# A change to a kernel

A Trainium2 kernel in Tile. Each change is traced through the code before it is run; then its result is given, and at the end why.

## The inputs

From the reference program:

~~~python
D_MODEL = 1024
BATCH = 1
SEQ = 256
DEPTH = 2
HEAD_DIM = 64
A_GROUPS = 4
A_CHUNK = 128
A_GROUP_DIM = 128
A_WIDTH = A_GROUPS * A_GROUP_DIM
B_PATTERNS = ((128, 1), (512, 4), (2048, 16))
B_GROUPS = len(B_PATTERNS)
B_HEADS_PER_GROUP = 4
B_WIDTH = B_GROUPS * B_HEADS_PER_GROUP * HEAD_DIM
B_OUT = B_HEADS_PER_GROUP * HEAD_DIM
B_QBLOCK = 128
C_HEADS = 8
C_WIDTH = C_HEADS * HEAD_DIM
C_QBLOCK = 128
N_BRANCH = 3
SPLIT_A = 2 * A_WIDTH
SPLIT_B = SPLIT_A + 3 * B_WIDTH
SPLIT_C = SPLIT_B + 3 * C_WIDTH
IN_COLS = SPLIT_C + N_BRANCH * D_MODEL
D_FF = 2816
EPS = 1e-6
kernel_name = "hybrid_gated_gmlp_dilated_stickbreaking_block"
_first_inputs = setup_inputs
_narrow_inputs = setup_inputs
~~~

The reference program's inputs, by name, type and shape:

~~~text
x: float32 [1, 256, 1024]
ffn1_pre_g: float32 [2, 1024]
ffn1_wi: float32 [2, 1024, 5632]
ffn1_wo: float32 [2, 2816, 1024]
ffn1_post_g: float32 [2, 1024]
mix_pre_g: float32 [2, 1024]
w_in: float32 [2, 1024, 7936]
a_ln_g: float32 [2, 512]
a_ln_b: float32 [2, 512]
a_ws: float32 [2, 4, 128, 128]
a_bs: float32 [2, 4, 128]
w_pa: float32 [2, 512, 1024]
w_pb: float32 [2, 256, 1024]
w_pc: float32 [2, 512, 1024]
w_o: float32 [2, 1024, 1024]
mix_post_g: float32 [2, 1024]
ffn2_pre_g: float32 [2, 1024]
ffn2_wi: float32 [2, 1024, 5632]
ffn2_wo: float32 [2, 2816, 1024]
ffn2_post_g: float32 [2, 1024]
~~~

## The kernel

This version passes the check below.

~~~python
import numpy as np
import heapq
import concourse.bass as bass
import concourse.tile as tile
from concourse import mybir
from concourse._compat import with_exitstack
from concourse.masks import make_identity
F32 = mybir.dt.float32
F32R = mybir.dt.float32r
AF = mybir.ActivationFunctionType
ALU = mybir.AluOpType
P = 128
DM = 1024
SEQ = 256
DEPTH = 2
DFF = 2816
NT = 2
KD = 8
NCH = DFF // 256
HD = 64
EPS = 1e-6
NEG = -1.0e30
UNITS = 106
NOSYNC = mybir.DependencyInfo(mybir.DependencyClass.NoSync, mybir.DependencyReason.DATA)
HF = (slice(0, 512), slice(512, 1024))
def f32(ap):
    return ap.bitcast(F32)
class Flag:
    on = False
class Clock:
    def __init__(self):
        self.now, self.ev, self.n, self.busy = 0.0, [], 0, False
    def start(self, co, delay=0.0):
        self.n += 1
        heapq.heappush(self.ev, (self.now + delay, self.n, co))
    def tick(self):
        if self.busy:
            return
        self.busy = True
        while self.ev and self.ev[0][0] <= self.now:
            co = heapq.heappop(self.ev)[2]
            try:
                self.start(co, next(co))
            except StopIteration:
                pass
        self.busy = False
    def pe(self, us):
        self.now += us
        self.tick()
    def until(self, cond):
        while not cond():
            assert self.ev
            self.now = max(self.now, self.ev[0][0])
            self.tick()
@with_exitstack
def trunk(ctx, tc, x, wpk, gains, lnp, wst, bst, consts, out, depth=DEPTH):
    nc = tc.nc
    V, S, G, T = nc.vector, nc.scalar, nc.gpsimd, nc.tensor
    ck = Clock()
    cp = ctx.enter_context(tc.tile_pool(name="cp", bufs=1))
    rp = ctx.enter_context(tc.tile_pool(name="rp", bufs=2))
    sp = ctx.enter_context(tc.tile_pool(name="sp", bufs=4))
    psc = ctx.enter_context(tc.tile_pool(name="psc", bufs=2, space=bass.MemoryType.PSUM))
    pmm = ctx.enter_context(tc.tile_pool(name="pmm", bufs=2, space=bass.MemoryType.PSUM))
    ptr = ctx.enter_context(tc.tile_pool(name="ptr", bufs=2, space=bass.MemoryType.PSUM))
    cnt = [0]
    def nm(s):
        cnt[0] += 1
        return f"{s}_{cnt[0]}"
    def sc_tile(n):
        return psc.tile([P, 2, 512], F32, tag="sc", name=nm(n))
    def tr_tile(n):
        return ptr.tile([P, 512], F32, tag="tr", name=nm(n))
    def w3_tile(n):
        return sp.tile([P, 768], F32, tag="w3", name=nm(n), bufs=4)
    NU = UNITS * depth
    RING = 8
    raws, halves, place = {}, {}, {}
    st_ = {"dma": 0, "pos": 0, "ring": 0, "free": RING}
    def dma_to(n):
        while st_["dma"] < min(n, NU):
            u = st_["dma"]
            t = rp.tile([P, 2048], F32, tag="raw", name=f"raw{u}", bufs=2)
            nc.sync.dma_start(t, wpk[u])
            raws[u] = t
            st_["dma"] += 1
    def splitter():
        for u in range(NU):
            dma_to(u + 2)
            halves[u] = []
            for q in range(2):
                gate = place.get(u)
                while st_["free"] <= 0 if gate is None else not gate.on:
                    yield 0.2
                    gate = place.get(u)
                if gate is not None:
                    h = sp.tile([P, 1024], F32R, tag="q4", name=f"hi{u}_{q}", bufs=9)
                    lo = sp.tile([P, 1024], F32R, tag="q4", name=f"lo{u}_{q}", bufs=9)
                else:
                    st_["free"] -= 1
                    h = rp.tile([P, 1024], F32R, tag="hi", name=f"hi{u}_{q}", bufs=RING)
                    lo = rp.tile([P, 1024], F32R, tag="lo", name=f"lo{u}_{q}", bufs=RING)
                r = raws[u][:, 1024 * q:1024 * q + 1024]
                S.copy(h, r)
                V.tensor_sub(lo, r, f32(h))
                halves[u].append((h, lo))
                yield 1.2
    def wcols(u, c, n):
        h, lo = halves[u][c // 1024]
        c %= 1024
        return h[:, c:c + n], lo[:, c:c + n]
    def take(n):
        u0 = st_["pos"]
        st_["pos"] += n
        return list(range(u0, u0 + n))
    def have(u, q):
        ck.until(lambda: u in halves and len(halves[u]) > q)
    def release(u):
        if u not in place:
            st_["free"] += 1
    ident = cp.tile([P, P], F32, tag="ident", name="ident")
    make_identity(nc, ident)
    mh = cp.tile([P, 1], F32, tag="mh", name="mh")
    G.memset(mh, -0.5)
    xs = [cp.tile([P, DM], F32, tag=f"x{tt}", name=f"x{tt}") for tt in range(NT)]
    gl = {}
    def gain(i):
        if i not in gl and i < 6 * depth:
            t = sp.tile([P, DM], F32, tag="gain", name=f"gain{i}", bufs=2)
            (G if i else nc.sync).dma_start(t, gains[i:i + 1, :].broadcast_to([P, DM]))
            gl[i] = t
        return gl.get(i)
    nc.sync.dma_start(xs[0], x[0:P, :])
    gain(0)
    dma_to(1)
    nc.sync.dma_start(xs[1], x[P:SEQ, :])
    dma_to(2)
    gain(1)
    cst = cp.tile([P, 1792], F32, tag="cst", name="cst")
    G.dma_start(cst, consts)
    mB = [cst[:, 768:1152], cst[:, 0:768]]
    nU = cst[:, 1152:1280]
    nO = cst[:, 1280:1408]
    mC = cst[:, 1408:1792]
    hh = cp.tile([P, NT, KD, P], F32R, tag="hh", name="hh")
    hl = cp.tile([P, NT, KD, P], F32R, tag="hl", name="hl")
    hready = [None, None]
    lastpow = [None]
    def rstd_of(s0, s1, mul=1.0):
        r = sp.tile([P, 2], F32, tag="st", name=nm("rs"), bufs=8)
        e = EPS / (mul * mul)
        if s1 is None:
            i = G.tensor_scalar(r[:, 0:1], s0, e, None, op0=ALU.add)
        else:
            i = G.tensor_scalar(r[:, 0:1], s0, s1, e, op0=ALU.add, op1=ALU.add)
        if lastpow[0] is not None:
            tc.add_manual_dep(i.ins, lastpow[0].ins.name, NOSYNC, reason="Pool order")
        lastpow[0] = G.tensor_tensor(r[:, 1:2], r[:, 0:1], mh, op=ALU.pow)
        return r[:, 1:2]
    def hilo(h_out, l_out, src):
        S.copy(h_out, src)
        V.tensor_sub(l_out, src, f32(h_out))
    def to_T(src, tt, k0, n, h_dst, l_dst):
        tr = tr_tile("tr")
        for k in range(n):
            T.transpose(tr[:, k * P:(k + 1) * P], src[:, k * P:(k + 1) * P], ident)
        ck.pe(0.108 * n)
        v = tr[:, 0:n * P].rearrange("p (k t) -> p k t", t=P)
        hilo(h_dst[:, tt, k0:k0 + n, :], l_dst[:, tt, k0:k0 + n, :], v)
    def prenorm(tt, gi, flag, st=None):
        xn = sp.tile([P, DM], F32, tag="xn", name=nm("xn"), bufs=2)
        st = sp.tile([P, 2], F32, tag="ss", name=nm("ss"), bufs=4)
        for i, h in enumerate(HF):
            S.activation(xn[:, h], xs[tt][:, h], AF.Square, scale=DM ** -0.5, accum_out=st[:, i:i + 1])
            if i == 0:
                yield 1.2
        r = rstd_of(st[:, 0:1], st[:, 1:2])
        yield 1.9
        for h in HF:
            V.scalar_tensor_tensor(xn[:, h], xs[tt][:, h], r, gain(gi)[:, h], op0=ALU.mult, op1=ALU.mult)
        yield 1.0
        for i, h in enumerate(HF):
            to_T(xn[:, h], tt, 4 * i, 4, hh, hl)
            yield 0.7
        flag.on = True
    def post_sq(acc, yn, st, i, mul):
        S.activation(yn[:, HF[i]], acc[:, i, :], AF.Square, scale=DM ** -0.5 / mul, accum_out=st[:, i:i + 1])
    def chain(tt, gi, acc, yn, st, mul, nxt):
        post_sq(acc, yn, st, 1, mul)
        r = rstd_of(st[:, 0:1], st[:, 1:2], mul)
        yield 1.7
        for i, h in enumerate(HF):
            V.scalar_tensor_tensor(yn[:, h], acc[:, i, :], r, gain(gi)[:, h], op0=ALU.mult, op1=ALU.mult)
            V.tensor_add(xs[tt][:, h], xs[tt][:, h], yn[:, h])
            if nxt is None:
                nc.sync.dma_start(out[tt * P:(tt + 1) * P, h], xs[tt][:, h])
            yield 1.2
        if nxt is not None:
            f = Flag()
            hready[tt] = f
            yield from prenorm(tt, nxt, f)
    def mm3(o, ah, al, bh, bl, first, stop, n=512):
        T.matmul(o, ah, bh, start=first, stop=False)
        T.matmul(o, ah, bl, start=False, stop=False)
        T.matmul(o, al, bh, start=False, stop=stop)
        ck.pe(3 * (n / 2400 + 0.003))
    def chunk512(us, tt, rel):
        ck.until(lambda: hready[tt].on)
        ps = pmm.tile([P, 512], F32, tag="mm", name=nm("mm"))
        for k in range(KD):
            u = us[k // 4]
            have(u, k % 4 // 2)
            h, l = wcols(u, (k % 4) * 512, 512)
            mm3(ps, hh[:, tt, k, :], hl[:, tt, k, :], h, l, k == 0, k == KD - 1)
            if rel and k % 2:
                release(u)
        return ps
    def kunit(acc, unit, ah, al, tt, k0, ks, ktot, rel, half_done=None):
        order = [(k, hf) for hf in range(2) for k in range(2)] if half_done else \
                [(k, hf) for k in range(2) for hf in range(2)]
        for i, (k, hf) in enumerate(order):
            have(unit, k)
            h, l = wcols(unit, k * 1024 + hf * 512, 512)
            mm3(acc[:, hf, :], ah[:, tt, k0 + k, :], al[:, tt, k0 + k, :], h, l,
                ks + k == 0, ks + k == ktot - 1)
            if half_done and i == 1:
                half_done()
            if rel and (i in (2, 3) if half_done else i % 2):
                release(unit)
    def finish(tt, gi, acc, unit, ah, al, k0, ks, ktot, rel, mul, nxt):
        yn = sp.tile([P, DM], F32, tag="xn", name=nm("yn"), bufs=2)
        st = sp.tile([P, 2], F32, tag="ss", name=nm("ss"), bufs=4)
        kunit(acc, unit, ah, al, tt, k0, ks, ktot, rel, lambda: post_sq(acc, yn, st, 0, mul))
        ck.start(chain(tt, gi, acc, yn, st, mul, nxt), 0.2)
        ck.tick()
    def ffn(gi, nxt, first_gate):
        acc = [None, None]
        gT, gf = {}, {}
        always = Flag()
        always.on = True
        if first_gate is not None:
            place[st_["pos"]] = first_gate
        place[st_["pos"] + 32] = always
        def wi(us, j, tt, rel):
            ps = chunk512(us, tt, rel)
            if tt == 0:
                t = sp.tile([P, 2, NT, 2, P], F32R, tag="t4", name=nm("gT"), bufs=5)
                gT[j] = (t[:, 0], t[:, 1])
            f = gf[j, tt] = Flag()
            def co():
                sg = w3_tile("sg")
                S.activation(sg[:, 0:256], ps[:, 0:256], AF.Silu)
                V.tensor_mul(sg[:, 0:256], ps[:, 256:512], sg[:, 0:256])
                yield 2.0
                to_T(sg, tt, 0, 2, *gT[j])
                yield 1.0
                f.on = True
            ck.start(co(), 0.2)
        def wo(unit, j, tt, rel):
            ck.until(lambda: gf[j, tt].on)
            if acc[tt] is None:
                acc[tt] = sc_tile("acc")
            if j == NCH - 1:
                finish(tt, gi + 1, acc[tt], unit, *gT[j], 0, 2 * j, 2 * NCH, rel, 0.5, nxt)
            else:
                kunit(acc[tt], unit, *gT[j], tt, 0, 2 * j, 2 * NCH, rel)
        ua, ub = take(2), take(2)
        wi(ua, 0, 0, False)
        wi(ub, 1, 0, False)
        wi(ua, 0, 1, True)
        wi(ub, 1, 1, True)
        for j in range(2, NCH - 1):
            uo = take(1)[0]
            wo(uo, j - 2, 0, False)
            wo(uo, j - 2, 1, True)
            us = take(2)
            wi(us, j, 0, False)
            wi(us, j, 1, True)
        us, uo = take(2), take(3)
        for tt in range(NT):
            wi(us, NCH - 1, tt, tt == 1)
            for i in range(3):
                wo(uo[i], NCH - 3 + i, tt, tt == 1)
    def mixer(l, gi, nxt):
        def big(n):
            return sp.tile([P, 1024], F32, tag="q4", name=nm(n), bufs=9)
        ln = sp.tile([P, 2, 512], F32, tag="t4", name=nm("ln"), bufs=5)
        for i in range(2):
            G.dma_start(ln[:, i, :], lnp[l, i:i + 1, :].broadcast_to([P, 512]))
        ws = sp.tile([P, 4, P], F32, tag="ws", name=nm("ws"), bufs=1)
        G.dma_start(ws, wst[l].rearrange("p (g t) -> p g t", g=4))
        G.affine_select(out=ws, in_=ws, pattern=[[0, 4], [1, P]], compare_op=ALU.is_ge,
                        fill=0.0, base=0, channel_multiplier=-1)
        bs = sp.tile([P, 4], F32, tag="bs", name=nm("bs"), bufs=1)
        G.dma_start(bs, bst[l])
        def yt(n):
            return tuple(sp.tile([P, NT, n, P], F32R, tag="t4", name=nm("yT"), bufs=5) for _ in range(2))
        yT = {"A": yt(4)}
        t = sp.tile([P, 2, NT, 2, P], F32R, tag="t4", name=nm("yT"), bufs=5)
        yT["B"] = (t[:, 0], t[:, 1])
        yT["C"] = yt(4)
        u_ = big("u").rearrange("p (t c) -> p t c", t=2)
        v_ = big("v").rearrange("p (t c) -> p t c", t=2)
        yA = [Flag(), Flag()]
        last_gelu = [None]
        def branchA(tt, ps):
            last_gelu[0] = S.activation(v_[:, tt, :], ps, AF.Gelu_apprx_tanh)
            yield 1.0
            v = v_[:, tt, :]
            st = sp.tile([P, 8], F32, tag="bn", name=nm("bn"), bufs=2)
            V.bn_stats(st[:, 0:6], v)
            V.bn_aggr(st[:, 6:8], st[:, 0:6])
            r = rstd_of(st[:, 7:8], None)
            yield 2.2
            V.tensor_scalar(v, v, st[:, 6:7], r, op0=ALU.subtract, op1=ALU.mult)
            V.tensor_mul(v, v, ln[:, 0, :])
            V.tensor_add(v, v, ln[:, 1, :])
            yield 3.0
            tr = tr_tile("sv")
            for g in range(4):
                T.matmul(tr[:, g * P:(g + 1) * P], ws[:, g, :], v[:, g * P:(g + 1) * P],
                         start=True, stop=True)
            ck.pe(0.87)
            yield 0.2
            for g in range(4):
                sl = slice(g * P, (g + 1) * P)
                V.scalar_tensor_tensor(u_[:, tt, sl], tr[:, sl], bs[:, g:g + 1], u_[:, tt, sl],
                                       op0=ALU.add, op1=ALU.mult)
            yield 3.0
            to_T(u_[:, tt, :], tt, 0, 4, *yT["A"])
            yA[tt].on = True
        ua, ub = take(2), take(2)
        for tt in range(NT):
            ps = chunk512(ua, tt, tt == 1)
            S.activation(u_[:, tt, :], ps, AF.Gelu_apprx_tanh)
            ps = chunk512(ub, tt, tt == 1)
            ck.start(branchA(tt, ps), 0.2)
        def qk(us, qscale):
            ps = sc_tile("qk")
            for cb in range(4):
                o = ps[:, cb // 2, (cb % 2) * 256:(cb % 2) * 256 + 256].rearrange("p (t c) -> p t c", t=2)
                for k in range(KD):
                    have(us[k // 4], k % 4 // 2)
                    h, lo = wcols(us[k // 4], (k % 4) * 512 + cb * P, P)
                    mm3(o, h, lo, hh[:, :, k, :], hl[:, :, k, :], k == 0, k == KD - 1, 256)
                    if cb == 3 and k % 2:
                        release(us[k // 4])
                if cb == 1:
                    t = big("qk").rearrange("p (c t) -> p c t", c=4)
                    q = ps[:, 0, :].rearrange("p (c t) -> p c t", c=2)
                    if qscale == 1.0:
                        V.tensor_copy(t[:, 0:2, :], q)
                    else:
                        V.tensor_scalar(t[:, 0:2, :], q, qscale, None, op0=ALU.mult)
            S.copy(t[:, 2:4, :], ps[:, 1, :].rearrange("p (c t) -> p c t", c=2))
            return t
        qkB = [qk(take(2), 1.0) for _ in range(3)]
        ck.until(lambda: last_gelu[0] is not None)
        pre = S.preload_act_table_set("natural_log_exp_and_others")
        tc.add_manual_dep(pre.ins, last_gelu[0].ins.name, NOSYNC, reason="table order")
        vB = sp.tile([P, NT, 768], F32, tag="vB", name=nm("vB"), bufs=1)
        us = take(2)
        for tt in range(NT):
            S.copy(vB[:, tt, 0:512], chunk512(us, tt, tt == 1))
        u = take(1)[0]
        for tt in range(NT):
            ps = pmm.tile([P, 512], F32, tag="mm", name=nm("mmv"))
            for k in range(KD):
                have(u, k // 4)
                h, lo = wcols(u, k * 256, 256)
                mm3(ps[:, 0:256], hh[:, tt, k, :], hl[:, tt, k, :], h, lo, k == 0, k == KD - 1, 256)
                if tt == 1 and k % 4 == 3:
                    release(u)
            S.copy(vB[:, tt, 512:768], ps[:, 0:256])
        acts = []
        def act(*a, **k):
            i = S.activation(*a, **k)
            if not acts:
                tc.add_manual_dep(i.ins, pre.ins.name, NOSYNC, reason="table order")
            acts.append(i)
        doneB, doneC = Flag(), Flag()
        def softmax(sc, w, tt):
            p = w3_tile("pB")[:, 0:w]
            st = sp.tile([P, 4], F32, tag="stB", name=nm("stB"), bufs=4)
            V.tensor_tensor_reduce(out=p, in0=sc[:, 0:w], in1=mB[tt], scale=HD ** -0.5, scalar=NEG,
                                   op0=ALU.add, op1=ALU.max, accum_out=st[:, 0:1])
            G.tensor_scalar(st[:, 1:2], st[:, 0:1], -1.0, None, op0=ALU.mult)
            yield 0.4 + w * 0.00105
            act(p, p, AF.Exp, bias=st[:, 1:2], accum_out=st[:, 2:3])
            yield 0.5 + w * 0.00085
            V.reciprocal(st[:, 3:4], st[:, 2:3])
            V.tensor_scalar(p, p, st[:, 3:4], None, op0=ALU.mult)
            yield 0.4 + w * 0.0006
            return p
        def transp3(p, step, dst, on_act):
            tr = tr_tile("trB")
            for g in range(3):
                T.transpose(tr[:, g * P:(g + 1) * P], p[:, g * step:g * step + P], ident)
            ck.pe(0.33)
            src = tr[:, 0:384].rearrange("p (g t) -> p g t", g=3)
            if on_act:
                S.copy(dst, src)
            else:
                V.tensor_copy(dst, src)
        def branchB():
            for i in range(4):
                r0, pr = 64 * (i % 2), i // 2
                rs = slice(r0, r0 + 64)
                s0 = tr_tile("s0B")
                for g in range(3):
                    T.matmul(s0[:, g * P:g * P + P], qkB[g][rs, pr, 0:P], qkB[g][rs, 2 + pr, 0:P],
                             start=True, stop=True)
                ck.pe(0.66)
                s1 = sc_tile("s1B").rearrange("p b c -> p (b c)")
                for g in range(3):
                    T.matmul(s1[:, g * 256:g * 256 + 256], qkB[g][rs, pr, P:256], qkB[g][rs, 2 + pr, :],
                             start=True, stop=True)
                ck.pe(1.3)
                p0 = yield from softmax(s0, 384, 0)
                pa = w3_tile("paB").rearrange("p (g t) -> p g t", g=3)
                transp3(p0, P, pa[:, :, 0:P], True)
                p1 = yield from softmax(s1, 768, 1)
                pb = w3_tile("pbB")[:, 0:384].rearrange("p (g t) -> p g t", g=3)
                transp3(p1, 256, pa[:, :, P:256], True)
                transp3(p1[:, P:], 256, pb, False)
                yield 1.0
                av = tr_tile("avB")[rs, 0:256]
                for g in range(3):
                    c = (g * 4 + i) * HD
                    T.matmul(av, vB[:, 0, c:c + HD], pa[:, g, :], start=g == 0, stop=False)
                for g in range(3):
                    c = (g * 4 + i) * HD
                    T.matmul(av[:, P:256], vB[:, 1, c:c + HD], pb[:, g, :], start=False, stop=g == 2)
                ck.pe(1.95)
                hilo(yT["B"][0][rs, :, pr, :], yT["B"][1][rs, :, pr, :],
                     av.rearrange("p (t c) -> p t c", t=2))
                yield 1.0
            doneB.on = True
        def branchC():
            for hp in range(4):
                qt, pp = qkC[hp // 2], hp % 2
                zp = sc_tile("z")
                for r in range(2):
                    rs = slice(64 * r, 64 * r + 64)
                    T.matmul(zp[:, r, 0:256], qt[rs, 2 + pp, 0:P], qt[rs, pp, :], start=True, stop=True)
                    T.matmul(zp[:, r, 256:384], qt[rs, 2 + pp, P:256], qt[rs, pp, P:256],
                             start=True, stop=True)
                ck.pe(1.3)
                yield 0.2
                z = sp.tile([P, 768], F32, tag="xn", name=nm("zC"), bufs=2).rearrange("p (r c) -> p r c", r=2)
                e = sp.tile([P, 768], F32, tag="xn", name=nm("eC"), bufs=2).rearrange("p (r c) -> p r c", r=2)
                V.tensor_add(z, zp[:, :, 0:384], mC.unsqueeze(1).broadcast_to([P, 2, 384]))
                yield 1.1
                act(e, z, AF.Abs)
                yield 0.8
                act(e, e, AF.Exp, scale=-1.0)
                yield 0.8
                act(e, e, AF.Ln, bias=1.0)
                yield 1.2
                V.scalar_tensor_tensor(e, z, 0.0, e, op0=ALU.max, op1=ALU.add)
                yield 1.2
                cu = sc_tile("cu")
                for r in range(2):
                    T.matmul(cu[:, r, 0:256], nU, e[:, r, 0:256], start=True, stop=False)
                    T.matmul(cu[:, r, P:256], nO, e[:, r, 256:384], start=False, stop=True)
                    T.matmul(cu[:, r, 256:384], nU, e[:, r, 256:384], start=True, stop=True)
                ck.pe(1.74)
                yield 0.2
                V.tensor_add(z, cu[:, :, 0:384], z)
                yield 1.1
                act(e, z, AF.Exp)
                yield 1.2
                av = tr_tile("avC")
                for r in range(2):
                    rs = slice(64 * r, 64 * r + 64)
                    c = slice((2 * hp + r) * HD, (2 * hp + r + 1) * HD)
                    T.matmul(av[rs, 0:256], vC[:, 0, c], e[:, r, 0:256], start=True, stop=False)
                    T.matmul(av[rs, P:256], vC[:, 1, c], e[:, r, 256:384], start=False, stop=True)
                ck.pe(1.3)
                hilo(yT["C"][0][:, :, hp, :], yT["C"][1][:, :, hp, :],
                     av[:, 0:256].rearrange("p (t c) -> p t c", t=2))
                yield 0.5
            doneC.on = True
        qkC = [qk(take(2), HD ** -0.5) for _ in range(2)]
        ck.start(branchB(), 1.0)
        vC = big("vC").rearrange("p (t c) -> p t c", t=2)
        us = take(2)
        for tt in range(NT):
            S.copy(vC[:, tt, :], chunk512(us, tt, tt == 1))
        ck.start(branchC(), 1.0)
        gt = []
        for c in range(6):
            us = take(2)
            t = big("gate").rearrange("p (t c) -> p t c", t=2)
            for tt in range(NT):
                ps = chunk512(us, tt, tt == 1)
                if tt:
                    S.copy(t[:, tt, :], ps)
                else:
                    V.tensor_copy(t[:, tt, :], ps)
            gt.append(t)
        ck.until(lambda: doneB.on and doneC.on and yA[0].on and yA[1].on)
        for c in range(6):
            i = S.activation(gt[c], gt[c], AF.Sigmoid)
            tc.add_manual_dep(i.ins, acts[-1].ins.name, NOSYNC, reason="table order")
        m = [big("mg"), big("mg")]
        place_ok = Flag()
        place[st_["pos"] + 9] = place_ok
        def mT(tt, f):
            yield 1.4
            for i in range(2):
                to_T(m[tt][:, HF[i]], tt, 4 * i, 4, hh, hl)
                yield 1.2
            f.on = True
        for bi, (b, n) in enumerate((("A", 2), ("B", 1), ("C", 2))):
            us = take(n)
            for tt in range(NT):
                acc = sc_tile("pj")
                def merge(hf):
                    g = gt[2 * bi + hf][:, tt, :]
                    o = m[tt][:, HF[hf]]
                    if bi == 0:
                        V.tensor_mul(o, acc[:, hf, :], g)
                    else:
                        V.tensor_mul(g, acc[:, hf, :], g)
                        V.tensor_add(o, o, g)
                for j, u in enumerate(us):
                    kunit(acc, u, *yT[b], tt, 2 * j, 2 * j, 2 * n, tt == 1,
                          (lambda: merge(0)) if j == n - 1 else None)
                merge(1)
                if bi == 2:
                    f = Flag()
                    hready[tt] = f
                    ck.start(mT(tt, f), 0.5)
            if bi == 1:
                place_ok.on = True
        us = take(4)
        for tt in range(NT):
            f = hready[tt]
            ck.until(lambda: f.on)
            acc = sc_tile("wo")
            for j in range(3):
                kunit(acc, us[j], hh, hl, tt, 2 * j, 2 * j, KD, tt == 1)
            finish(tt, gi + 1, acc, us[3], hh, hl, 6, 6, KD, tt == 1, 1.0, nxt)
        return place_ok
    ck.start(splitter(), 7.0)
    for tt in range(NT):
        hready[tt] = Flag()
        ck.start(prenorm(tt, 0, hready[tt]), 4.0 + 4 * tt)
    for l in range(depth):
        b = 6 * l
        ffn(b, b + 2, None)
        gain(b + 3)
        mixer(l, b + 2, b + 4)
        gain(b + 5)
        ffn(b + 4, b + 6 if l + 1 < depth else None, None)
        if l + 1 < depth:
            gain(b + 7)
    while ck.ev:
        ck.until(lambda: not ck.ev)
def pack(inp):
    units = []
    def put_cols(w):
        for q in range(2):
            units.append(w[512 * q:512 * q + 512].reshape(4, P, 512).transpose(1, 0, 2).reshape(P, 2048))
    def put_rows(w):
        for q in range(w.shape[0] // 256):
            units.append(w[256 * q:256 * q + 256].reshape(2, P, 1024).transpose(1, 0, 2).reshape(P, 2048))
    def ffn(wi, wo):
        def c(j):
            put_cols(np.concatenate([wi[:, 256 * j:256 * j + 256], wi[:, DFF + 256 * j:DFF + 256 * j + 256]], 1))
        def o(j):
            put_rows(wo[256 * j:256 * j + 256])
        c(0)
        c(1)
        for j in range(2, NCH - 1):
            o(j - 2)
            c(j)
        c(NCH - 1)
        for j in range(NCH - 3, NCH):
            o(j)
    for l in range(DEPTH):
        ffn(inp["ffn1_wi"][l], inp["ffn1_wo"][l])
        w = inp["w_in"][l]
        put_cols(w[:, 0:512])
        put_cols(w[:, 512:1024])
        q, k, v = 1024, 1024 + 768, 1024 + 1536
        for g in range(3):
            put_cols(np.concatenate([w[:, q + 256 * g:q + 256 * g + 256], w[:, k + 256 * g:k + 256 * g + 256]], 1))
        put_cols(w[:, v:v + 512])
        units.append(w[:, v + 512:v + 768].reshape(8, P, 256).transpose(1, 0, 2).reshape(P, 2048))
        q, k, v = 3328, 3328 + 512, 3328 + 1024
        for g in range(2):
            put_cols(np.concatenate([w[:, q + 256 * g:q + 256 * g + 256], w[:, k + 256 * g:k + 256 * g + 256]], 1))
        put_cols(w[:, v:v + 512])
        for c in range(6):
            put_cols(w[:, 4864 + 512 * c:4864 + 512 * c + 512])
        put_rows(inp["w_pa"][l])
        put_rows(inp["w_pb"][l])
        put_rows(inp["w_pc"][l])
        put_rows(inp["w_o"][l])
        ffn(inp["ffn2_wi"][l], inp["ffn2_wo"][l])
    assert len(units) == UNITS * DEPTH
    return np.ascontiguousarray(np.stack(units))
def const_block():
    t = np.arange(P)[:, None]
    c = np.zeros((P, 1792), np.float32)
    for tt, o in ((1, 0), (0, 768)):
        n = (tt + 1) * P
        s = np.arange(n)[None, :]
        d = t + tt * P - s
        ok = [(d >= 0) & (d <= 128), (d >= 0) & (d % 4 == 0), (d >= 0) & (d % 16 == 0)]
        c[:, o:o + 3 * n] = np.where(np.concatenate(ok, 1), 0.0, NEG)
    j = np.arange(P)[None, :]
    c[:, 1152:1280] = np.where(t >= j, -1.0, 0.0)
    c[:, 1280:1408] = -1.0
    c[:, 1408:1536] = np.where(t < j, 0.0, NEG)
    c[:, 1664:1792] = c[:, 1408:1536]
    return c
def kernel(**inputs):
    import concourse.bacc as bacc
    from concourse.bass_utils import run_bass_kernel_spmd
    inp = {k: np.asarray(v) for k, v in inputs.items()}
    gains = np.stack([inp[n][l] for l in range(DEPTH) for n in
                      ("ffn1_pre_g", "ffn1_post_g", "mix_pre_g", "mix_post_g", "ffn2_pre_g", "ffn2_post_g")])
    arrays = {
        "x": np.ascontiguousarray(inp["x"].reshape(SEQ, DM)),
        "wpk": pack(inp),
        "gains": np.ascontiguousarray(gains),
        "lnp": np.ascontiguousarray(np.stack([inp["a_ln_g"], inp["a_ln_b"]], 1)),
        "wst": np.ascontiguousarray(inp["a_ws"].transpose(0, 3, 1, 2).reshape(DEPTH, P, 512)),
        "bst": np.ascontiguousarray(inp["a_bs"].transpose(0, 2, 1)),
        "consts": const_block(),
    }
    nc = bacc.Bacc("TRN2", target_bir_lowering=False, num_devices=1)
    args = [nc.dram_tensor(n, a.shape, F32, kind="ExternalInput").ap() for n, a in arrays.items()]
    out = nc.dram_tensor("out", (SEQ, DM), F32, kind="ExternalOutput").ap()
    with tile.TileContext(nc) as tc:
        trunk(tc, *args, out)
    r = run_bass_kernel_spmd(nc, [arrays], core_ids=[0])
    return r.results[0]["out"].reshape(1, SEQ, DM)
~~~

## The check

Each version is built for the chip and then run in the instruction-level simulator with its race detector on. The run must end, and the outputs must be finite and agree with the reference within bounds. A version can fail by a data race, a semaphore race, a deadlock, NaN or inf, wrong values, a read of memory that it has not written, or a refusal by the build. The simulator fills memory that was never written with NaN and refuses most reads of bytes that still belong to an earlier tile. Tile gives a tile its slot at its first write; tiles of one tag take their slots in the order in which the code first writes them, while other ready work may be reordered; a deadlock over slots is found when the kernel is built.

## Change 1, to the kernel above

~~~diff
--- before.py
+++ after.py
@@ -25,6 +25,7 @@
 HF = (slice(0, 512), slice(512, 1024))
 def f32(ap):
     return ap.bitcast(F32)
+MANUAL = lambda ET: {ET.PE}
 class Flag:
     on = False
 class Clock:
@@ -60,7 +61,7 @@
     cp = ctx.enter_context(tc.tile_pool(name="cp", bufs=1))
     rp = ctx.enter_context(tc.tile_pool(name="rp", bufs=2))
     sp = ctx.enter_context(tc.tile_pool(name="sp", bufs=4))
-    psc = ctx.enter_context(tc.tile_pool(name="psc", bufs=2, space=bass.MemoryType.PSUM))
+    psc = ctx.enter_context(tc.tile_pool(name="psc", bufs=4, space=bass.MemoryType.PSUM))
     pmm = ctx.enter_context(tc.tile_pool(name="pmm", bufs=2, space=bass.MemoryType.PSUM))
     ptr = ctx.enter_context(tc.tile_pool(name="ptr", bufs=2, space=bass.MemoryType.PSUM))
     cnt = [0]
@@ -68,7 +69,7 @@
         cnt[0] += 1
         return f"{s}_{cnt[0]}"
     def sc_tile(n):
-        return psc.tile([P, 2, 512], F32, tag="sc", name=nm(n))
+        return psc.tile([P, 512], F32, tag="sc", name=nm(n))
     def tr_tile(n):
         return ptr.tile([P, 512], F32, tag="tr", name=nm(n))
     def w3_tile(n):
@@ -184,13 +185,13 @@
             yield 0.7
         flag.on = True
     def post_sq(acc, yn, st, i, mul):
-        S.activation(yn[:, HF[i]], acc[:, i, :], AF.Square, scale=DM ** -0.5 / mul, accum_out=st[:, i:i + 1])
+        S.activation(yn[:, HF[i]], acc[i], AF.Square, scale=DM ** -0.5 / mul, accum_out=st[:, i:i + 1])
     def chain(tt, gi, acc, yn, st, mul, nxt):
         post_sq(acc, yn, st, 1, mul)
         r = rstd_of(st[:, 0:1], st[:, 1:2], mul)
         yield 1.7
         for i, h in enumerate(HF):
-            V.scalar_tensor_tensor(yn[:, h], acc[:, i, :], r, gain(gi)[:, h], op0=ALU.mult, op1=ALU.mult)
+            V.scalar_tensor_tensor(yn[:, h], acc[i], r, gain(gi)[:, h], op0=ALU.mult, op1=ALU.mult)
             V.tensor_add(xs[tt][:, h], xs[tt][:, h], yn[:, h])
             if nxt is None:
                 nc.sync.dma_start(out[tt * P:(tt + 1) * P, h], xs[tt][:, h])
@@ -221,7 +222,7 @@
         for i, (k, hf) in enumerate(order):
             have(unit, k)
             h, l = wcols(unit, k * 1024 + hf * 512, 512)
-            mm3(acc[:, hf, :], ah[:, tt, k0 + k, :], al[:, tt, k0 + k, :], h, l,
+            mm3(acc[hf], ah[:, tt, k0 + k, :], al[:, tt, k0 + k, :], h, l,
                 ks + k == 0, ks + k == ktot - 1)
             if half_done and i == 1:
                 half_done()
@@ -259,7 +260,7 @@
         def wo(unit, j, tt, rel):
             ck.until(lambda: gf[j, tt].on)
             if acc[tt] is None:
-                acc[tt] = sc_tile("acc")
+                acc[tt] = [sc_tile("acc"), sc_tile("acc")]
             if j == NCH - 1:
                 finish(tt, gi + 1, acc[tt], unit, *gT[j], 0, 2 * j, 2 * NCH, rel, 0.5, nxt)
             else:
@@ -336,23 +337,24 @@
             ps = chunk512(ub, tt, tt == 1)
             ck.start(branchA(tt, ps), 0.2)
         def qk(us, qscale):
-            ps = sc_tile("qk")
-            for cb in range(4):
-                o = ps[:, cb // 2, (cb % 2) * 256:(cb % 2) * 256 + 256].rearrange("p (t c) -> p t c", t=2)
-                for k in range(KD):
-                    have(us[k // 4], k % 4 // 2)
-                    h, lo = wcols(us[k // 4], (k % 4) * 512 + cb * P, P)
-                    mm3(o, h, lo, hh[:, :, k, :], hl[:, :, k, :], k == 0, k == KD - 1, 256)
-                    if cb == 3 and k % 2:
-                        release(us[k // 4])
-                if cb == 1:
-                    t = big("qk").rearrange("p (c t) -> p c t", c=4)
-                    q = ps[:, 0, :].rearrange("p (c t) -> p c t", c=2)
-                    if qscale == 1.0:
-                        V.tensor_copy(t[:, 0:2, :], q)
-                    else:
-                        V.tensor_scalar(t[:, 0:2, :], q, qscale, None, op0=ALU.mult)
-            S.copy(t[:, 2:4, :], ps[:, 1, :].rearrange("p (c t) -> p c t", c=2))
+            t = big("qk").rearrange("p (c t) -> p c t", c=4)
+            for half in range(2):
+                ps = sc_tile("qk")
+                for cb in (2 * half, 2 * half + 1):
+                    o = ps[:, (cb % 2) * 256:(cb % 2) * 256 + 256].rearrange("p (t c) -> p t c", t=2)
+                    for k in range(KD):
+                        have(us[k // 4], k % 4 // 2)
+                        h, lo = wcols(us[k // 4], (k % 4) * 512 + cb * P, P)
+                        mm3(o, h, lo, hh[:, :, k, :], hl[:, :, k, :], k == 0, k == KD - 1, 256)
+                        if cb == 3 and k % 2:
+                            release(us[k // 4])
+                q = ps.rearrange("p (c t) -> p c t", c=2)
+                if half:
+                    S.copy(t[:, 2:4, :], q)
+                elif qscale == 1.0:
+                    V.tensor_copy(t[:, 0:2, :], q)
+                else:
+                    V.tensor_scalar(t[:, 0:2, :], q, qscale, None, op0=ALU.mult)
             return t
         qkB = [qk(take(2), 1.0) for _ in range(3)]
         ck.until(lambda: last_gelu[0] is not None)
@@ -379,17 +381,24 @@
                 tc.add_manual_dep(i.ins, pre.ins.name, NOSYNC, reason="table order")
             acts.append(i)
         doneB, doneC = Flag(), Flag()
-        def softmax(sc, w, tt):
+        def softmax(scs, tt):
+            w = 384 * (tt + 1)
             p = w3_tile("pB")[:, 0:w]
-            st = sp.tile([P, 4], F32, tag="stB", name=nm("stB"), bufs=4)
-            V.tensor_tensor_reduce(out=p, in0=sc[:, 0:w], in1=mB[tt], scale=HD ** -0.5, scalar=NEG,
-                                   op0=ALU.add, op1=ALU.max, accum_out=st[:, 0:1])
-            G.tensor_scalar(st[:, 1:2], st[:, 0:1], -1.0, None, op0=ALU.mult)
-            yield 0.4 + w * 0.00105
-            act(p, p, AF.Exp, bias=st[:, 1:2], accum_out=st[:, 2:3])
+            st = sp.tile([P, 5], F32, tag="stB", name=nm("stB"), bufs=4)
+            c = 0
+            for i, sc in enumerate(scs):
+                n = sc.shape[-1]
+                V.tensor_tensor_reduce(out=p[:, c:c + n], in0=sc, in1=mB[tt][:, c:c + n], scale=HD ** -0.5,
+                                       scalar=st[:, 0:1] if i else NEG, op0=ALU.add, op1=ALU.max,
+                                       accum_out=st[:, i:i + 1])
+                c += n
+            i = len(scs) - 1
+            G.tensor_scalar(st[:, 2:3], st[:, i:i + 1], -1.0, None, op0=ALU.mult)
+            yield 0.5 + w * 0.00105
+            act(p, p, AF.Exp, bias=st[:, 2:3], accum_out=st[:, 3:4])
             yield 0.5 + w * 0.00085
-            V.reciprocal(st[:, 3:4], st[:, 2:3])
-            V.tensor_scalar(p, p, st[:, 3:4], None, op0=ALU.mult)
+            V.reciprocal(st[:, 4:5], st[:, 3:4])
+            V.tensor_scalar(p, p, st[:, 4:5], None, op0=ALU.mult)
             yield 0.4 + w * 0.0006
             return p
         def transp3(p, step, dst, on_act):
@@ -411,15 +420,15 @@
                     T.matmul(s0[:, g * P:g * P + P], qkB[g][rs, pr, 0:P], qkB[g][rs, 2 + pr, 0:P],
                              start=True, stop=True)
                 ck.pe(0.66)
-                s1 = sc_tile("s1B").rearrange("p b c -> p (b c)")
+                s1 = [sc_tile("s1B"), sc_tile("s1B")[:, 0:256]]
                 for g in range(3):
-                    T.matmul(s1[:, g * 256:g * 256 + 256], qkB[g][rs, pr, P:256], qkB[g][rs, 2 + pr, :],
+                    T.matmul(s1[g // 2][:, g % 2 * 256:g % 2 * 256 + 256], qkB[g][rs, pr, P:256], qkB[g][rs, 2 + pr, :],
                              start=True, stop=True)
                 ck.pe(1.3)
-                p0 = yield from softmax(s0, 384, 0)
+                p0 = yield from softmax([s0[:, 0:384]], 0)
                 pa = w3_tile("paB").rearrange("p (g t) -> p g t", g=3)
                 transp3(p0, P, pa[:, :, 0:P], True)
-                p1 = yield from softmax(s1, 768, 1)
+                p1 = yield from softmax(s1, 1)
                 pb = w3_tile("pbB")[:, 0:384].rearrange("p (g t) -> p g t", g=3)
                 transp3(p1, 256, pa[:, :, P:256], True)
                 transp3(p1[:, P:], 256, pb, False)
@@ -439,17 +448,18 @@
         def branchC():
             for hp in range(4):
                 qt, pp = qkC[hp // 2], hp % 2
-                zp = sc_tile("z")
+                zp = [sc_tile("z"), sc_tile("z")]
                 for r in range(2):
                     rs = slice(64 * r, 64 * r + 64)
-                    T.matmul(zp[:, r, 0:256], qt[rs, 2 + pp, 0:P], qt[rs, pp, :], start=True, stop=True)
-                    T.matmul(zp[:, r, 256:384], qt[rs, 2 + pp, P:256], qt[rs, pp, P:256],
+                    T.matmul(zp[r][:, 0:256], qt[rs, 2 + pp, 0:P], qt[rs, pp, :], start=True, stop=True)
+                    T.matmul(zp[r][:, 256:384], qt[rs, 2 + pp, P:256], qt[rs, pp, P:256],
                              start=True, stop=True)
                 ck.pe(1.3)
                 yield 0.2
                 z = sp.tile([P, 768], F32, tag="xn", name=nm("zC"), bufs=2).rearrange("p (r c) -> p r c", r=2)
                 e = sp.tile([P, 768], F32, tag="xn", name=nm("eC"), bufs=2).rearrange("p (r c) -> p r c", r=2)
-                V.tensor_add(z, zp[:, :, 0:384], mC.unsqueeze(1).broadcast_to([P, 2, 384]))
+                for r in range(2):
+                    V.tensor_add(z[:, r, :], zp[r][:, 0:384], mC)
                 yield 1.1
                 act(e, z, AF.Abs)
                 yield 0.8
@@ -459,14 +469,15 @@
                 yield 1.2
                 V.scalar_tensor_tensor(e, z, 0.0, e, op0=ALU.max, op1=ALU.add)
                 yield 1.2
-                cu = sc_tile("cu")
+                cu = [sc_tile("cu"), sc_tile("cu")]
                 for r in range(2):
-                    T.matmul(cu[:, r, 0:256], nU, e[:, r, 0:256], start=True, stop=False)
-                    T.matmul(cu[:, r, P:256], nO, e[:, r, 256:384], start=False, stop=True)
-                    T.matmul(cu[:, r, 256:384], nU, e[:, r, 256:384], start=True, stop=True)
+                    T.matmul(cu[r][:, 0:256], nU, e[:, r, 0:256], start=True, stop=False)
+                    T.matmul(cu[r][:, P:256], nO, e[:, r, 256:384], start=False, stop=True)
+                    T.matmul(cu[r][:, 256:384], nU, e[:, r, 256:384], start=True, stop=True)
                 ck.pe(1.74)
                 yield 0.2
-                V.tensor_add(z, cu[:, :, 0:384], z)
+                for r in range(2):
+                    V.tensor_add(z[:, r, :], cu[r][:, 0:384], z[:, r, :])
                 yield 1.1
                 act(e, z, AF.Exp)
                 yield 1.2
@@ -515,14 +526,14 @@
         for bi, (b, n) in enumerate((("A", 2), ("B", 1), ("C", 2))):
             us = take(n)
             for tt in range(NT):
-                acc = sc_tile("pj")
+                acc = [sc_tile("pj"), sc_tile("pj")]
                 def merge(hf):
                     g = gt[2 * bi + hf][:, tt, :]
                     o = m[tt][:, HF[hf]]
                     if bi == 0:
-                        V.tensor_mul(o, acc[:, hf, :], g)
+                        V.tensor_mul(o, acc[hf], g)
                     else:
-                        V.tensor_mul(g, acc[:, hf, :], g)
+                        V.tensor_mul(g, acc[hf], g)
                         V.tensor_add(o, o, g)
                 for j, u in enumerate(us):
                     kunit(acc, u, *yT[b], tt, 2 * j, 2 * j, 2 * n, tt == 1,
@@ -538,26 +549,28 @@
         for tt in range(NT):
             f = hready[tt]
             ck.until(lambda: f.on)
-            acc = sc_tile("wo")
+            acc = [sc_tile("wo"), sc_tile("wo")]
             for j in range(3):
                 kunit(acc, us[j], hh, hl, tt, 2 * j, 2 * j, KD, tt == 1)
             finish(tt, gi + 1, acc, us[3], hh, hl, 6, 6, KD, tt == 1, 1.0, nxt)
         return place_ok
-    ck.start(splitter(), 7.0)
-    for tt in range(NT):
-        hready[tt] = Flag()
-        ck.start(prenorm(tt, 0, hready[tt]), 4.0 + 4 * tt)
-    for l in range(depth):
-        b = 6 * l
-        ffn(b, b + 2, None)
-        gain(b + 3)
-        mixer(l, b + 2, b + 4)
-        gain(b + 5)
-        ffn(b + 4, b + 6 if l + 1 < depth else None, None)
-        if l + 1 < depth:
-            gain(b + 7)
-    while ck.ev:
-        ck.until(lambda: not ck.ev)
+    ET = mybir.EngineType
+    with tc.manual_schedule(engines=MANUAL(ET)):
+        ck.start(splitter(), 7.0)
+        for tt in range(NT):
+            hready[tt] = Flag()
+            ck.start(prenorm(tt, 0, hready[tt]), 4.0 + 4 * tt)
+        for l in range(depth):
+            b = 6 * l
+            ffn(b, b + 2, None)
+            gain(b + 3)
+            mixer(l, b + 2, b + 4)
+            gain(b + 5)
+            ffn(b + 4, b + 6 if l + 1 < depth else None, None)
+            if l + 1 < depth:
+                gain(b + 7)
+        while ck.ev:
+            ck.until(lambda: not ck.ev)
 def pack(inp):
     units = []
     def put_cols(w):
~~~

### Trace

1. The diff in order:
 - `MANUAL` is a new module-level lambda returning `{ET.PE}`.
 - `psc` goes from 2 to 4 bufs, and `sc_tile` shrinks from [P,2,512] to [P,512], one bank.
 - `post_sq`, `chain` and `kunit` index `acc[i]` or `acc[hf]`, and `wo` makes `acc[tt]` a list of two tiles.
 - `qk` takes one sc tile per half; its `big("qk")` call moves to the top.
 - `softmax` takes a list of score pieces; `st` grows to 5 columns, and the second reduce starts from `st[:, 0:1]`.
 - `s1`, `zp`, `cu`, `pj` and the output `acc` become pairs, and the C adds run once per r.
 - The whole emission is wrapped in `tc.manual_schedule(engines=MANUAL(ET))`, so PE keeps code order.

2. PSUM space. The old total is 2·2 + 2 + 2 = 8 banks; the new one is 4·1 + 2 + 2 = 8 banks. The Trainium skill gives 8 banks of 2 KiB per partition, so it fits exactly. `st` grows from 16 to 20 bytes, which is negligible.

3. `qk`. Half 0 runs cb 0 and 1 at columns 0 and 256; half 1 runs cb 2 and 3 at the same columns of a second tile. Each cb is a full k=0..7 group whose `start` comes after the previous group ended, so clearing the bank's bits loses no pending sum. Half 0 fills `t[:, 0:2]`, half 1 `t[:, 2:4]`. Releases still occur at cb 3. Does the earlier `big` call change q4 slot order? The slot is taken at first write, which is still the vector copy after cb 1, so it does not.

4. `softmax`. For tt=0, w=384: one piece, `st[:, 0:1]` gets the max, i=0, and the negation reads column 0. For tt=1, w=768: pieces are 512 and 256 wide. Groups g=0,1 go to `s1[0]` at 0 and 256, and g=2 to `s1[1]` at 0. The mask slices are 0:512 and 512:768 of `mB[1]`, so columns match. The second reduce starts from column 0, written by the first, and writes the overall max to column 1; i=1 and column 1 is negated into column 2. Exp reads column 2 and sums to 3; the reciprocal goes 3 to 4. Every column is written before it is read.

5. Is the `[P,1]` initial value legal? Each reduce has one PSUM tensor, one SBUF tensor and an SBUF pointer scalar. The Trainium skill's VectorE page allows a `[P, 1]` per-partition scalar, and all SBUF operands start at partition 0. The same page warns that a same-engine read of a fresh statistic can be stale without a semaphore; Tile tracks the write and read of `st` and generates the wait. Whether this builder accepts an AP in that keyword is not printed and stays a small build risk.

6. Branch C. `z[:, r, :]` is [P,384], as are `zp[r][:, 0:384]` and `mC`, so the broadcast is no longer needed. The z matmuls for r=0 and r=1 use different row tiles but go to different tiles, hence different banks. In `cu[r]`, the first group covers 0:256, the accumulation into 128:256 follows, and only then comes `start=True` at 256:384. It clears bits after the accumulation is over. Values are kept.

7. `kunit` pairs. With `half_done` the order is (0,0),(1,0),(0,1),(1,1); `half_done` runs after i=1, when `acc[0]` is complete. It reads a bank that PE no longer writes while PE moves to `acc[1]`. In both orders the half's start is ks+k==0. `merge` is called within its own iteration, so its closure sees the right pair.

8. Does the fixed PE order deadlock over sc slots? The test is whether each tile's slot has all its earlier readers emitted before its first write.
 - FFN: `acc[0]` and `acc[1]` use 4 tiles. Chain reads are emitted about 4.3 us after `finish`, and the next sc writes come after several 5.19 us chunks.
 - Branches: s1B holds 2 tiles across yields and z 2, giving 4. The z adds are emitted before `cu` is written, and the cu adds before the next z. The next s1B follows its predecessor's reduce. Peak is 4.
 - pj: merges are emitted at once, so live tiles are 2. Output: tt=0 holds 2, tt=1 takes the other 2.
 
 It closes.

9. The tr and mm tags. `s0` is reduced before softmax's first yield; trB, avB and avC are evacuated at once; only `sv` stays live over a 0.2 yield, and the two branchA runs lie about 10 us apart. For mm, a coroutine reads `ps` 0.2 after its chunk, inside the next chunk, so two slots suffice.

10. Does the q4 tag stall PE? Before the gates u, v, qkB×3, qkC×2 and vC hold 8 of 9 slots. Gate 0 takes the ninth, gates 1 and 2 need u and v, and gate 3 needs qkB. If gate 3's copy were emitted before branchB's end, later chunks would exhaust the 2 mm slots and block the in-order PE in front of branchB's matmuls. One branchB trip is about 4.9 us of PE plus 7.7 of yields, 12.6; four trips are over 50 us. Of that time B's own PE takes about 20 and C's about 13, leaving under 19 us for the main thread, of which vC takes 10.4. So fewer than one gate of 10.4 us is emitted by that ideal end, and tick rounding to 0.65 us leaves roughly two. Gate 3's first copy comes after more than 30 us of gate chunks. branchB has been emitted by then, so gates 3, 4 and 5 find qkB released. `m` is written only after `doneB.on and doneC.on`, freeing qkC and vC.

11. Other tags. t4: ln, yA×2, yB and yC×2 are 6 over 5 slots, but ln's last reads in branchA precede yC's write. w3: p0, pa, p1, pb are 4 over 4. xn: z and e pair up, and `finish` takes yn after branch C ends. The ring tiles are gated by `free`, raised only after the reads are emitted.

12. One exception to step 8's test: `gain(b + 3)` is emitted right after `ffn`, before chain(1) reads gain b+1, whose slot it needs. It is a Pool DMA; Pool is not in `{ET.PE}`, and chain(1) needs gains b+1 and b+2, not b+3. The DMA can be placed later, with no cycle through PE.

13. Do the manual edges close a cycle with PE order? `pre` follows an already emitted gelu, the first act follows `pre`, and sigmoids follow `acts[-1]` after both branches. All point backwards in emission order. How `manual_schedule` works inside is not printed.

14. Forecast. No race, wrong column or slot cycle was found. The riskiest new access is PE's fixed order against the gate copies' q4 slots, closed by the branchB timing. The remaining doubt is the builder's acceptance of the pointer scalar and the schedule call. A pass is expected.

Verdict before the run: it passes the check (chance of passing: 81 in 100).

### Result

The version passed the check.

## Why change 1 passed

A near version deadlocked:

~~~text
DeadlockException: Deadlock detected!
Tile gain3_1556 (needed by I-1557, InstDMACopy from kernel.py::131) is waiting for a slot of tag 'gain' of pool 'sp' (bufs=2); all of that tag's slots are held by gain1_90, gain2_1502.
Tile raw39_1695 (needed by I-1696, InstDMACopy from kernel.py::85) is waiting for a slot of tag 'raw' of pool 'rp' (bufs=2); all of that tag's slots are held by raw37_1519, raw38_1551.
If the tiles on a line above must be live at the same time, raise bufs= for their tag or give some of them another tag.
  line 641, in kernel: with tile.TileContext(nc) as tc:
~~~

From that version to this one (the hunks that bear on the fault; 14 others are left out):

~~~diff
--- before.py
+++ after.py
@@ -26,5 +26,5 @@
 def f32(ap):
     return ap.bitcast(F32)
-MANUAL = lambda ET: {ET.PE, ET.Activation, ET.DVE, ET.Pool}
+MANUAL = lambda ET: {ET.PE}
 class Flag:
     on = False
~~~

The place most likely to break was slot order under a fixed engine order. `gain(b + 3)` is emitted straight after `ffn`. `finish` starts `chain` with a 0.2 delay and no further `ck.pe`, so chain(1) is still unemitted. The gain DMA is on Pool and takes a slot of a two-slot tag. Chain(1) must still read gain b+1, and first needs `r` from `rstd_of`, two Pool instructions.

`MANUAL = lambda ET: {ET.PE}` keeps only PE in code order, so the Pool DMA may be placed after `rstd_of`. PE does not wait on gain b+3.

The near version also listed `ET.Activation, ET.DVE, ET.Pool`. Its message shows `gain3_1556` waiting on slots held by `gain1_90` and `gain2_1502`. In fixed Pool order the DMA stands before chain(1)'s `rstd_of`, so gain1's last reader never runs. `raw39_1695` is likely downstream: the `V.tensor_sub` calls that free `raw37_1519` and `raw38_1551` queue on DVE behind chain(1)'s `V.scalar_tensor_tensor`, which waits for `r`.

The rule, from the message and code: an in-order engine must not meet a tile's first write ahead of one of its own instructions that the release of that tile's slot waits on. The PSUM splitting does not enter into that message; whether it is needed under PE order was not run.

On a chip. No chip run of this version is shown, and a pass in the simulator leaves that open.

The trace in hindsight. The forecast was right. Step 12 decided it: it found the very gain DMA that the near version deadlocks on, and closed it by Pool's absence from the set, though it did not trace `rstd_of` as the link. Step 8 is off: "Chain reads are emitted about 4.3 us after `finish`"; the last read of `acc` is at 0.2 + 1.7 + 1.2 = 3.1, and 4.3 is where the chain's prenorm begins. The conclusion stands, since four chunks of 5.19 come before the mixer's first sc tile. Step 12's "One exception" undercounts: `gain(b + 5)` after `mixer` and `gain(b + 7)` after the second `ffn` are likewise emitted before a chain(1) that still reads gain b+3 or b+5, and the same answer covers them. Step 5's "Each reduce has one PSUM tensor, one SBUF tensor and an SBUF pointer scalar" holds only for the second reduce of the 768-wide case; the others take `NEG`. Recounted and holding: 8 banks, 7.7 of yields and 4.9 of PE per B trip. Steps 5 and 13 left the pointer scalar and `manual_schedule` open as unprinted; the result settles both for this build and simulator.

To carry over. When a Tile change fixes the order of some engines, check on each listed engine whether a first write that needs a slot is emitted ahead of an instruction that the slot's last reader depends on. A prefetch DMA issued from that engine's queue counts.
